# A change to a kernel

A Trainium2 kernel in Tile. Each change is traced through the code before it is run; then its result is given, and at the end why.

## The inputs

From the reference program:

~~~python
D_MODEL = 1024
BATCH = 1
SEQ = 256
DEPTH = 2
DN_HEADS = 8
DN_DK = 128
DN_DV = 128
DN_CONV = 4
DN_CHUNK = 64
SB_HEADS = 8
SB_DH = 64
SB_BLOCK = 128
D_FF = 3584
N_EXPERTS = 8
TOP_K = 2
MOE_BLOCK = 128
EPS = 1e-6
N_DENSE = (DEPTH + 1) // 2
N_MOE = DEPTH // 2
N_BRANCH = 2
DN_QK = DN_HEADS * DN_DK
DN_V = DN_HEADS * DN_DV
SB_W = SB_HEADS * SB_DH
_WIDTHS = (2 * DN_QK + DN_V, DN_V, DN_HEADS, DN_HEADS, SB_W, SB_W, SB_W, N_BRANCH * D_MODEL)
IN_COLS = sum(_WIDTHS)
SPLIT_AT = tuple(int(s) for s in np.cumsum(_WIDTHS)[:-1])
kernel_name = "hybrid_deltanet_stickbreaking_moe_adaln"
_drawn_inputs = setup_inputs
def setup_inputs(seed: int = 0) -> dict:
    key = jax.random.key(seed)
    ks = jax.random.split(key, 26)
    f32 = jnp.float32
    def nrm(k, shape, scale):
        return jax.random.normal(k, shape, f32) * scale
    L = DEPTH
    dt = jnp.exp(jax.random.uniform(ks[9], (L, DN_HEADS), f32, math.log(1e-3), math.log(1e-1)))
    return {
        "x": nrm(ks[0], (BATCH, SEQ, D_MODEL), 1.0),
        "c": nrm(ks[1], (BATCH, D_MODEL), 1.0),
        "ada_w": nrm(ks[2], (L, D_MODEL, 6 * D_MODEL), 0.5 * D_MODEL ** -0.5),
        "ada_b": nrm(ks[3], (L, 6 * D_MODEL), 0.02),
        "norm_mix": 1.0 + nrm(ks[4], (L, D_MODEL), 0.05),
        "norm_ffn": 1.0 + nrm(ks[5], (L, D_MODEL), 0.05),
        "w_in": nrm(ks[6], (L, D_MODEL, IN_COLS), D_MODEL ** -0.5),
        "conv_w": nrm(ks[7], (L, DN_CONV, 2 * DN_QK + DN_V), DN_CONV ** -0.5),
        "dn_a_log": jnp.log(jax.random.uniform(ks[8], (L, DN_HEADS), f32, 1.0, 16.0)),
        "dn_dt_bias": dt + jnp.log(-jnp.expm1(-dt)),
        "dn_out_norm": 1.0 + nrm(ks[10], (L, DN_DV), 0.05),
        "w_up_dn": nrm(ks[11], (L, DN_V, D_MODEL), DN_V ** -0.5),
        "w_up_sb": nrm(ks[12], (L, SB_W, D_MODEL), SB_W ** -0.5),
        "w_out": nrm(ks[13], (L, D_MODEL, D_MODEL), D_MODEL ** -0.5),
        "ffn_w1": nrm(ks[14], (N_DENSE, D_MODEL, D_FF), D_MODEL ** -0.5),
        "ffn_w3": nrm(ks[15], (N_DENSE, D_MODEL, D_FF), D_MODEL ** -0.5),
        "ffn_w2": nrm(ks[16], (N_DENSE, D_FF, D_MODEL), D_FF ** -0.5),
        "router_w": nrm(ks[17], (N_MOE, D_MODEL, N_EXPERTS), D_MODEL ** -0.5),
        "router_b": nrm(ks[18], (N_MOE, N_EXPERTS), 0.01),
        "moe_w1": nrm(ks[19], (N_MOE, N_EXPERTS, D_MODEL, D_FF), D_MODEL ** -0.5),
        "moe_w3": nrm(ks[20], (N_MOE, N_EXPERTS, D_MODEL, D_FF), D_MODEL ** -0.5),
        "moe_w2": nrm(ks[21], (N_MOE, N_EXPERTS, D_FF, D_MODEL), D_FF ** -0.5),
        "final_norm": 1.0 + nrm(ks[22], (D_MODEL,), 0.05),
    }
def setup_inputs(seed=0):
    import zlib
    import numpy as np
    out = dict(_drawn_inputs(seed))
    spreads = {}
    factors = {'norm_mix': 2.989, 'dn_out_norm': 5.083, 'router_b': 32.734, 'norm_ffn': 4.529}
    for name, (base, spread) in spreads.items():
        noise = np.random.default_rng([zlib.crc32(name.encode()), seed]).standard_normal(out[name].shape)
        drawn = base * np.exp(spread * noise) if base else spread * noise
        out[name] = __import__('jax').numpy.asarray(drawn.astype(out[name].dtype))
    for name, factor in factors.items():
        out[name] = (out[name] * factor).astype(out[name].dtype)
    return out
~~~

## The kernel

This version passes the check below. Parts that the changes do not touch are left out, as marked.

~~~python
from collections import deque
from contextlib import ExitStack, contextmanager
from itertools import chain
import numpy as np
import concourse.bass as bass
import concourse.tile as tile
from concourse import mybir
from concourse._compat import with_exitstack
F32 = mybir.dt.float32
F32R = mybir.dt.float32r
BF16 = mybir.dt.bfloat16
I32 = mybir.dt.int32
U32 = mybir.dt.uint32
AF = mybir.ActivationFunctionType
ALU = mybir.AluOpType
AX = mybir.AxisListType
P = 128
S = 256
D = 1024
KC = D // P
H = 8
HP = H // 2
CH = 64
NCH = S // CH
DEPTH = 2
DFF = 3584
NE = 8
SBH = 8
SBD = 64
EPS = 1e-6
NEG = -1e30
C_K, C_V, C_Z, C_BA, C_SQ, C_SK, C_SV, C_GD, C_GS = 1024, 2048, 3072, 4096, 4112, 4624, 5136, 5648, 6672
CST = {}
def constants():
    cols, at = [], 0
    def put(name, a):
        nonlocal at
        CST[name] = (at, at + a.shape[1])
        at += a.shape[1]
        cols.append(a.astype(np.float32))
    p = np.arange(P)[:, None]
    j = np.arange(P)[None, :]
    c = p % CH
    e = np.arange(CH)[None, :]
    put("ident", p == j)
    put("t64", c <= e)
    put("sl", e < c)
    for k in range(6):
        put(f"m{k}", ((c >> (k + 1)) == (e >> (k + 1))) & ((c >> k) & 1 == 1) & ((e >> k) & 1 == 0))
    put("i64", c == e)
    put("tril", p >= j)
    put("before", p < j)
    put("iota", np.broadcast_to(j, (P, P)))
    CST["kept"] = (0, at)
    tri = np.where(p < j, 0.0, NEG)
    put("mask", np.concatenate([tri, np.zeros((P, P)), tri], axis=1))
    return np.ascontiguousarray(np.concatenate(cols, axis=1))
_CST = constants()
@with_exitstack
def trunk_kernel(
    ctx: ExitStack,
    tc: tile.TileContext,
    x_in, c_in, ada_w, ada_b, norm_mix, norm_ffn, w_in, conv_w, dn_a_log, dn_dt_bias, dn_out_norm,
    w_up_dn, w_up_sb, w_out, ffn_w1, ffn_w3, ffn_w2, router_w, router_b, moe_w1, moe_w3, moe_w2,
    final_norm, cst_in, out, tap=lambda name, ap: None, stop=None,
):
    nc = tc.nc
    V, A, G, T = nc.vector, nc.scalar, nc.gpsimd, nc.tensor
    pc = ctx.enter_context(tc.tile_pool(name="pc", bufs=1))
    pw = ctx.enter_context(tc.tile_pool(name="pw", bufs=1))
    fixed = dict(raw=3, hi=3, lo=3, sm=28)
    phase_m = dict(r8=4, r4=2, f8=6, f4=6, t2=6, i2=5, s2=4)
    banks_m = dict(g=2, s=2, a=3, v=1)
    phase_f = dict(raw2=3, hi2=3, lo2=3, r8=2, f4=4, t2=4, t2r=4)
    phase_b = dict(raw2=4, hi2=2, lo2=2, r4=6, f8=1, f4=2, t2=5, t2r=4, gt=2, xn=2, pe=2, pte=2)
    pools = dict(raw=pw, hi=pw, lo=pw, sm=pc)
    bufs = dict(fixed)
    uid = [0]
    def mk(tag, shape, dt=F32):
        uid[0] += 1
        import sys
        fr=sys._getframe(1)
        while fr.f_code.co_name in ('bank','sm'): fr=fr.f_back
        return pools[tag].tile(shape, dt, tag=tag, name=f"{tag}_{fr.f_code.co_name}{fr.f_lineno}_{uid[0]}", bufs=bufs[tag])
    turn = {}
    def ring(kind):
        own = bufs[kind + "2"] if kind + "2" in pools else 0
        i = turn.get(kind, 0)
        turn[kind] = (i + 1) % (bufs[kind] + own)
        return kind if i < bufs[kind] else kind + "2"
    @contextmanager
    def phase(name, tags, banks):
        with (
            tc.tile_pool(name=name, bufs=1, reuse_waits="tile") as pool,
            tc.tile_pool(name=name + "p", bufs=1, space=bass.MemoryType.PSUM, reuse_waits="tile") as pp,
        ):
            for t, n in tags.items():
                pools[t], bufs[t] = pool, n
            for t, n in banks.items():
                pools[t], bufs[t] = pp, n
            turn.clear()
            yield
        for t in tags:
            del pools[t]
    def bank(tag):
        return mk(tag, [P, 512])
    def sm(shape, dt=F32):
        n = int(np.prod(shape[1:]))
        t = mk("sm", [P, 16], dt)
        r = t[:, :n]
        if len(shape) == 3:
            r = r.rearrange("p (a b) -> p a b", b=shape[2])
        return r
    csil = pc.tile([P, KC], F32, tag="csil", name="csil")
    nc.scalar.dma_start(csil, c_in[0].rearrange("(k p) -> p k", p=P))
    A.activation(csil, csil, AF.Silu)
    kept = CST["kept"][1]
    cst = pc.tile([P, kept], F32, tag="cst", name="cst")
    nc.scalar.dma_start(cst, cst_in[:, 0:kept])
    C = {k: cst[:, a:b] for k, (a, b) in CST.items() if b <= kept}
    ident = C["ident"]
    ones = pc.tile([P, P], F32, tag="ones", name="ones")
    G.memset(ones, 1.0)
    identb = pc.tile([P, P], BF16, tag="identb", name="identb")
    maskb = pc.tile([P, 3 * P], BF16, tag="maskb", name="maskb")
    A.copy(identb, ident)
    x = pc.tile([P, 2, D], F32, tag="x", name="x")
    nc.scalar.dma_start(x, x_in[0].rearrange("(b p) d -> p b d", p=P))
    cols = [pc.tile([P, 80], F32, tag=f"cols{l}", name=f"cols{l}") for l in range(DEPTH)]
    convc = [pc.tile([P, 4, 24], F32, tag=f"conv{l}", name=f"conv{l}") for l in range(DEPTH)]
    hrow = pc.tile([P, 2, 2 * H], F32, tag="hrow", name="hrow")
    def setup(l):
        if l == 0:
            mask = mk("t2", [P, 512])[:, : 3 * P]
            nc.scalar.dma_start(mask, cst_in[:, kept : kept + 3 * P])
            A.copy(maskb, mask)
        rows = mk("t2", [P, 512])[:, :P]
        G.memset(rows, 0.0)
        nc.scalar.dma_start(rows[0:48, :], ada_b[l].rearrange("(r p) -> r p", p=P))
        nc.scalar.dma_start(rows[48:56, :], norm_mix[l].rearrange("(r p) -> r p", p=P))
        nc.scalar.dma_start(rows[56:64, :], norm_ffn[l].rearrange("(r p) -> r p", p=P))
        nc.scalar.dma_start(rows[64:65, :], dn_out_norm[l : l + 1, :])
        rows2 = mk("t2", [P, 512])[:, :P]
        G.memset(rows2, 0.0)
        nc.scalar.dma_start(rows2[0:96, :], conv_w[l].rearrange("j (r p) -> (j r) p", p=P))
        ps = bank("a")
        T.transpose(ps[:, 0:P], rows, ident)
        T.transpose(ps[:, P : 2 * P], rows2, ident)
        A.copy(cols[l], ps[:, 0:80])
        A.copy(convc[l], ps[:, P : P + 96].rearrange("p (j r) -> p j r", r=24))
        nc.scalar.dma_start(hrow[:, l, 0:H], dn_dt_bias[l : l + 1, :].partition_broadcast(P))
        nc.scalar.dma_start(hrow[:, l, H : 2 * H], dn_a_log[l : l + 1, :].partition_broadcast(P))
    modc = [pc.tile([P, 48], F32, tag=f"mod{l}", name=f"mod{l}") for l in range(DEPTH)]
    def ada_unit(l, m, acc, q):
        raw = mk("raw", [P, 2048])
        rv = raw.rearrange("p (k n) -> p k n", n=D)
        nc.sync.dma_start(
            rv, ada_w[l, 256 * q : 256 * q + 256, m * D : (m + 1) * D].rearrange("(k p) n -> p k n", p=P)
        )
        for k in range(2):
            s = csil[:, 2 * q + k : 2 * q + k + 1]
            if q == 0 and k == 0:
                V.tensor_scalar(acc, rv[:, k, :], s, None, ALU.mult)
            else:
                V.scalar_tensor_tensor(acc, rv[:, k, :], s, acc, ALU.mult, ALU.add)
    def ada_end(l, m, acc):
        ps = bank("a")
        for j in range(KC):
            T.matmul(ps[:, j : j + 1], acc[:, j * P : (j + 1) * P], ones[:, 0:1], start=True, stop=True)
        V.tensor_add(modc[l][:, m * KC : (m + 1) * KC], ps[:, 0:KC], cols[l][:, m * KC : (m + 1) * KC])
    ada_todo = []
    def ada_queue(l, mods):
        for m in mods:
            acc = []
            for q in range(4):
                def unit(l=l, m=m, q=q, acc=acc):
                    if q == 0:
                        acc.append(mk("f4", [P, D]))
                    ada_unit(l, m, acc[0], q)
                    if q == 3:
                        ada_end(l, m, acc[0])
                ada_todo.append(unit)
    def ada_tick(n=1):
        for _ in range(n):
            if ada_todo:
                ada_todo.pop(0)()
    awc = [pc.tile([P, 2, KC], F32, tag=f"aw{l}", name=f"aw{l}") for l in range(DEPTH)]
    def rsqrt(v, shape):
        n = int(np.prod(shape[1:]))
        y, a, b = sm([P, n]), sm([P, n]), sm([P, n])
        V.tensor_scalar(y.bitcast(I32), v.bitcast(I32), -0.5, 1597463007.0, ALU.mult, ALU.add)
        for _ in range(3):
            V.tensor_mul(a, y, y)
            V.scalar_tensor_tensor(b, a, -0.5, v, ALU.mult, ALU.mult)
            V.scalar_tensor_tensor(y, b, 1.5, y, ALU.add, ALU.mult)
        return y
    def load(src, kc, n):
        raw = mk(ring("raw"), [P, 2048])
        rv = raw[:, : kc * n].rearrange("p (k n) -> p k n", n=n)
        nc.sync.dma_start(rv, src)
        return rv
    def split(part, kc, n):
        hi = mk(ring("hi"), [P, 1024], F32R)
        lo = mk(ring("lo"), [P, 1024], F32R)
        hv = hi[:, : kc * n].rearrange("p (k n) -> p k n", n=n)
        lv = lo[:, : kc * n].rearrange("p (k n) -> p k n", n=n)
        A.copy(hv, part)
        V.tensor_sub(lv, part, hv.bitcast(F32))
        return hv, lv
    pieces = deque()
    def fill(n):
        for _ in range(n):
            while pieces and next(pieces[0], pieces) is pieces:
                pieces.popleft()
    def drain(gens):
        for g in gens:
            for _ in g:
                pass
    def until(g):
        while g in pieces:
            fill(1)
    def gemm_t(src, kc, n, act, each):
        xh, xl = act
        rv = load(src.rearrange("(k p) n -> p k n", p=P), kc, n)
        for b0 in range(n // 256):
            ps = bank("g")
            pv = ps.rearrange("p (b t) -> p b t", t=S)
            for b in range(2):
                cb = 2 * b0 + b
                hv, lv = split(rv[:, :, cb * P : (cb + 1) * P], kc, P)
                for k in range(kc):
                    T.matmul(pv[:, b, :], hv[:, k, :], xh[:, k, :], start=(k == 0), stop=False)
                for k in range(kc):
                    T.matmul(pv[:, b, :], hv[:, k, :], xl[:, k, :], start=False, stop=False)
                for k in range(kc):
                    T.matmul(pv[:, b, :], lv[:, k, :], xh[:, k, :], start=False, stop=(k == kc - 1))
                if b == 0:
                    yield
            each(b0, pv)
            yield
    def gemm_n(src, act, each):
        xh, xl = act
        rv = load(src.rearrange("(k p) n -> p k n", p=P), KC, 256)
        parts = [split(rv[:, 4 * q : 4 * q + 4, :], 4, 256) for q in range(2)]
        ps = bank("g")
        pv = ps.rearrange("p (b t) -> p b t", t=256)
        for b in range(2):
            w = slice(b * P, (b + 1) * P)
            for q, (hv, lv) in enumerate(parts):
                for i in range(4):
                    k = 4 * q + i
                    T.matmul(pv[:, b, :], xh[:, k, w], hv[:, i, :], start=(k == 0), stop=False)
                    T.matmul(pv[:, b, :], xl[:, k, w], hv[:, i, :], start=False, stop=False)
                for i in range(4):
                    k = 4 * q + i
                    T.matmul(pv[:, b, :], xh[:, k, w], lv[:, i, :], start=False, stop=(k == KC - 1))
            if b == 0:
                yield
        each(pv)
        yield
    ssp = pc.tile([P, 2, 4], F32, tag="ssp", name="ssp")
    def sumsq(b, w, part):
        junk = mk("t2", [P, 512])[:, : w.stop - w.start]
        A.activation(junk, x[:, b, w], AF.Square, accum_out=ssp[:, b, part : part + 1])
    def inv_rms(parts):
        v, y, t, h = sm([P, 2]), sm([P, 2]), sm([P, 2]), sm([P, 2])
        V.tensor_reduce(v, ssp[:, :, 0:parts], AX.X, ALU.add)
        V.tensor_scalar(v, v, 1.0 / D, EPS, ALU.mult, ALU.add)
        V.tensor_scalar(y.bitcast(I32), v.bitcast(I32), -0.5, 1597463007.0, ALU.mult, ALU.add)
        V.tensor_scalar(h, v, -0.5, None, ALU.mult)
        cols = [slice(b, b + 1) for b in range(2)]
        for _ in range(3):
            for c in cols:
                V.scalar_tensor_tensor(t[:, c], y[:, c], h[:, c], y[:, c], ALU.mult, ALU.mult)
            for c in cols:
                V.scalar_tensor_tensor(y[:, c], t[:, c], 1.5, y[:, c], ALU.add, ALU.mult)
        return y
    def unit_rows(parts):
        r = inv_rms(parts)
        xn = []
        for b in range(2):
            t = mk("f4", [P, D])
            V.tensor_scalar(t, x[:, b, :], r[:, b : b + 1], None, ALU.mult)
            xn.append(t)
        return xn
    def scales(l, first):
        m_sc, w0 = (1, 48) if first else (4, 56)
        aw = awc[l][:, 0 if first else 1]
        V.scalar_tensor_tensor(
            aw, modc[l][:, m_sc * KC : (m_sc + 1) * KC], 1.0, cols[l][:, w0 : w0 + KC], ALU.add, ALU.mult
        )
        return aw
    def normed(l, first, xn):
        scales(l, first)
        m_sh = 0 if first else 3
        hh = mk("r8", [P, KC, S], F32R)
        hl = mk("r8", [P, KC, S], F32R)
        for g in range(KC // 2):
            ps = bank("a")
            pv = ps.rearrange("p (k t) -> p k t", t=S)
            for k in range(2):
                for b in range(2):
                    kc = 2 * g + k
                    T.transpose(pv[:, k, b * P : (b + 1) * P], xn[b][:, kc * P : (kc + 1) * P], ident)
            h32 = mk("t2", [P, 512]).rearrange("p (k t) -> p k t", t=S)
            affine(hh[:, 2 * g : 2 * g + 2, :], hl[:, 2 * g : 2 * g + 2, :], h32, pv, l, 0 if first else 1, m_sh, 2 * g)
        return hh, hl
    def affine(hi, lo, h32, pv, l, i, m_sh, kc0):
        for k in range(2):
            aw = awc[l][:, i, kc0 + k : kc0 + k + 1]
            sh = modc[l][:, m_sh * KC + kc0 + k : m_sh * KC + kc0 + k + 1]
            A.activation(hi[:, k, :], pv[:, k, :], AF.Identity, bias=sh, scale=aw)
            V.tensor_scalar(h32[:, k, :], pv[:, k, :], aw, sh, ALU.mult, ALU.add)
        V.tensor_sub(lo, h32, hi.bitcast(F32))
    def narrow_weights(src, n):
        raw = mk("t2", [P, 512])[:, : KC * n].rearrange("p (k n) -> p k n", n=n)
        nc.scalar.dma_start(raw, src.rearrange("(k p) n -> p k n", p=P))
        w = mk(ring("hi"), [P, 1024], F32R)
        G.memset(w.bitcast(F32), 0.0)
        wv = w.rearrange("p (k n) -> p k n", n=P)
        A.copy(wv[:, :, 0:n], raw)
        V.tensor_sub(wv[:, :, n : 2 * n], raw, wv[:, :, 0:n].bitcast(F32))
        return wv
    def narrow(wv, n, act):
        ps = bank("a")
        for i, part in enumerate(act):
            for k in range(KC):
                T.matmul(ps[:, 0:S], wv[:, k, :], part[:, k, :], start=(i == 0 and k == 0), stop=(i == 1 and k == KC - 1))
        t = mk("t2", [P, 512])
        A.copy(t[0 : 2 * n, 0:S], ps[0 : 2 * n, 0:S])
        ps = bank("a")
        for b in range(2):
            T.transpose(ps[:, 2 * n * b : 2 * n * (b + 1)], t[0 : 2 * n, b * P : (b + 1) * P], ident[0 : 2 * n, 0 : 2 * n])
        return ps[:, 0 : 4 * n].rearrange("p (b h n) -> p b n h", b=2, h=2)
    def gate_rows(l, m):
        gt = mk("gt" if "gt" in pools else "f4", [P, D])
        for j in range(2):
            ps = bank("a")
            dg = mk("t2", [P, 4, P])
            V.tensor_tensor(
                dg, ident.unsqueeze(1).broadcast_to([P, 4, P]),
                modc[l][:, m * KC + 4 * j : m * KC + 4 * j + 4].unsqueeze(2).broadcast_to([P, 4, P]), ALU.mult,
            )
            T.matmul(ps, ones, dg.rearrange("p k n -> p (k n)"), start=True, stop=True)
            A.copy(gt[:, j * 512 : (j + 1) * 512], ps)
        return gt
    def mixer(l, act, wba, router=None):
        wl = w_in[l]
        ba = pc.tile([P, 2, 16], F32, tag="ba", name=f"ba{l}")
        V.tensor_reduce(ba, narrow(wba, 16, act), AX.X, ALU.add)
        bg = pc.tile([P, 2, 16], F32, tag="bg", name=f"bg{l}")
        e0, e1, e2 = sm([P, 2, H]), sm([P, 2, H]), sm([P, 2, H])
        A.activation(e0, ba[:, :, 0:H], AF.Exp, scale=-1.0)
        V.tensor_scalar(e0, e0, 1.0, None, ALU.add)
        V.reciprocal(bg[:, :, 0:H], e0)
        nega = sm([P, H])
        A.activation(nega, hrow[:, l, H : 2 * H], AF.Exp)
        V.tensor_tensor(e1, ba[:, :, H : 2 * H], hrow[:, l, 0:H].unsqueeze(1).broadcast_to([P, 2, H]), ALU.add)
        A.activation(e2, e1, AF.Abs)
        A.activation(e2, e2, AF.Exp, scale=-1.0)
        A.activation(e2, e2, AF.Ln, bias=1.0)
        V.scalar_tensor_tensor(e1, e1, 0.0, e2, ALU.max, ALU.add)
        V.scalar_tensor_tensor(
            bg[:, :, H : 2 * H], e1, -1.0, nega.unsqueeze(1).broadcast_to([P, 2, H]), ALU.mult, ALU.mult
        )
        hs = pc.tile([P, 6, HP, NCH], F32, tag="hs", name=f"hs{l}")
# ... lines 367 to 408 left out
        elast = pc.tile([P, NCH, H], F32, tag="elast", name=f"elast{l}")
# ... lines 410 to 423 left out
        def conv(pv, base, out):
# ... lines 425 to 430 left out
            for b in range(2):
                i = base + b
                for j in (2, 1, 0):
                    s = 3 - j
                    V.scalar_tensor_tensor(
                        dst[:, b, s:], src[:, b, : S - s], cw[:, j, i : i + 1], dst[:, b, s:], ALU.mult, ALU.add
                    )
            A.activation(
# ... lines 439 to 444 left out
        def natural(ct):
            ps = bank("v")
            pn = ps.rearrange("p (n d) -> p n d", d=P)
            for n in range(NCH):
                T.transpose(pn[:, n, :], ct[:, n].rearrange("p h c -> p (h c)"), ident)
            return pn
        def inv_norm(ct):
            sqr = mk("t2", [P, NCH, P])
            A.activation(sqr, ct.rearrange("p n h c -> p n (h c)"), AF.Square)
            ps = bank("s")
            for n in range(NCH):
                T.matmul(ps[:, n : n + 1], sqr[:, n, :], ones[:, 0:1], start=True, stop=True)
            v = sm([P, NCH])
            V.tensor_scalar(v, ps[:, 0:NCH], EPS, None, ALU.add)
            return rsqrt(v, [P, NCH])
        def on_k(p, pv):
            ct = mk("t2", [P, NCH, 2, CH])
            conv(pv, 8 + 2 * p, ct)
            rk = inv_norm(ct)
            pn = natural(ct)
            V.tensor_tensor(kn[:, p], pn, rk.unsqueeze(2).broadcast_to([P, NCH, P]), ALU.mult)
            ps = bank("v")
            for n in range(NCH):
                T.transpose(ps[:, n * P : (n + 1) * P], kn[:, p, n, :], ident)
            A.copy(kT[:, p].rearrange("p n h c -> p (n h c)"), ps)
        def on_q(p, pv):
            ct = qT[:, p]
            conv(pv, 2 * p, ct)
            rq = inv_norm(ct)
            V.tensor_scalar(rqs[:, p], rq, float(P**-0.5), None, ALU.mult)
        def on_v(p, pv):
            ct = mk("t2", [P, NCH, 2, CH])
            conv(pv, 16 + 2 * p, ct)
            pn = natural(ct)
            V.tensor_tensor(vb[:, p], pn, beta[:, p].unsqueeze(2).broadcast_to([P, NCH, P]), ALU.mult)
# ... lines 480 to 482 left out
        def proj(base, u, each):
            yield from gemm_t(wl[:, base + 256 * u : base + 256 * u + 256], KC, 256, act, lambda _, pv: each(u, pv))
        def z_unit(u):
            yield from proj(C_Z, u, lambda u, pv: A.activation(zs[:, 2 * u : 2 * u + 2, :], pv, AF.Silu))
            ada_tick()
        def sq_unit(u):
            if u == 0:
                late["sqk"] = mk("f8", [P, 8, S])
            yield from proj(
                C_SQ, u,
                lambda u, pv: A.activation(late["sqk"][:, 2 * u : 2 * u + 2, :], pv, AF.Copy, scale=SBD**-0.5),
            )
        def sk_unit(u):
            yield from proj(C_SK, u, lambda u, pv: A.copy(late["sqk"][:, 4 + 2 * u : 6 + 2 * u, :], pv))
        def sv_unit(u):
            yield from gemm_n(wl[:, C_SV + 256 * u : C_SV + 256 * u + 256], act,
                              lambda pv: A.copy(sv[:, :, 256 * u : 256 * u + 256], pv))
# ... lines 500 to 506 left out
        def inner(f, src, dec, dst):
            pv = bank("a").rearrange("p (i e) -> p i e", e=CH)
            for i in range(8):
                q, n = 2 * f + i // NCH, i % NCH
                for hp in range(2):
                    o = slice(hp * CH, hp * CH + CH)
                    T.matmul(pv[o, i, :], kT[:, q, n, hp, :], src[:, q, n, hp, :], start=True, stop=True)
            V.tensor_tensor(dst[:, 8 * f : 8 * f + 8], pv, dec[:, 8 * f : 8 * f + 8], ALU.mult)
        def inner_q():
            for f in range(2):
                inner(f, qT, du, qk)
                for p in (2 * f, 2 * f + 1):
                    V.tensor_tensor(qT[:, p], qT[:, p], er[:, p], ALU.mult)
                    V.tensor_tensor(kn[:, p], kn[:, p], egl[:, p].unsqueeze(2).broadcast_to([P, NCH, P]), ALU.mult)
                yield
# ... lines 522 to 524 left out
        def blocks(lhsT, rhs):
            pv = bank("a").rearrange("p (i e) -> p i e", e=CH)
            for i in range(8):
                for hp in range(2):
                    o = slice(hp * CH, hp * CH + CH)
                    T.matmul(pv[o, i, :], lhsT[o, i, :], rhs[o, i, :], start=True, stop=True)
            return pv
        def inverse(f):
            hf = slice(8 * f, 8 * f + 8)
# ... lines 534 to 557 left out
        def stick():
            sq, sk = late["sqk"][:, 0:4], late["sqk"][:, 4:8]
            rows = [slice(hp * SBD, hp * SBD + SBD) for hp in range(2)]
            for q0 in (0, 2):
# ... lines 562 to 584 left out
                for at, t in heads:
                    V.scalar_tensor_tensor(t, at, 0.0, t, ALU.max, ALU.add)
                yield
                for i, (at, t) in enumerate(heads):
# ... lines 589 to 606 left out
        def gs_unit(u):
            if u == 0:
                late["ms"] = mk("f8", [P, KC, S])
            yield from proj(
                C_GS, u, lambda u, pv: A.copy(late["ms"][:, 2 * u : 2 * u + 2, :], pv)
            )
            ada_tick()
        def gd_unit(u):
            if u == 0:
                late["gd"] = mk("f8", [P, KC, S])
            yield from proj(
                C_GD, u, lambda u, pv: A.activation(late["gd"][:, 2 * u : 2 * u + 2, :], pv, AF.Tanh, scale=0.5)
            )
            ada_tick()
        def up_sb_unit(u):
            def each(b0, pv):
                ms = late["ms"][:, 4 * u + 2 * b0 : 4 * u + 2 * b0 + 2, :]
                V.scalar_tensor_tensor(ms, ms, 1.0, pv, ALU.add, ALU.mult)
            yield from gemm_t(w_up_sb[l][:, 512 * u : 512 * u + 512], 4, 512, (oh, ol), each)
            ada_tick()
        def side():
            st, gs = stick(), chain.from_iterable(gs_unit(u) for u in range(4))
            for _ in st:
                yield
                if next(gs, gs) is not gs:
                    yield
            yield from gs
            for u in range(4):
                ms = late["ms"][:, 2 * u : 2 * u + 2, :]
                A.activation(ms, ms, AF.Tanh, scale=0.5)
# ... lines 637 to 658 left out
        for n in range(NCH):
# ... lines 660 to 694 left out
            ss, v, s2 = sm([P, HP]), sm([P, HP]), sm([P, HP])
            V.tensor_reduce(ss, sqr, AX.X, ALU.add)
            V.tensor_mul(s2, rqs[:, :, n], rqs[:, :, n])
            V.scalar_tensor_tensor(v, ss, 1.0 / P, s2, ALU.mult, ALU.mult)
            V.tensor_scalar(v, v, EPS, None, ALU.add)
            rr = rsqrt(v, [P, HP])
            V.tensor_mul(rr, rr, rqs[:, :, n])
# ... lines 702 to 708 left out
            V.scalar_tensor_tensor(
                of, pT.rearrange("p (h c) -> p h c", c=CH), cols[l][:, 64:65], zs[:, :, tw], ALU.mult, ALU.mult
            )
            A.copy(th[:, :, tw], of)
# ... lines 713 to 721 left out
        for u in range(4):
            def on_dn(_, pv, u=u):
                w = slice(2 * u, 2 * u + 2)
                V.scalar_tensor_tensor(gd[:, w, :], gd[:, w, :], 1.0, pv, ALU.add, ALU.mult)
                V.tensor_add(ms[:, w, :], ms[:, w, :], gd[:, w, :])
                A.activation(mh[:, w, :], ms[:, w, :], AF.Copy, scale=0.5)
                V.scalar_tensor_tensor(
                    ml[:, w, :], ms[:, w, :], 0.5, mh[:, w, :].bitcast(F32), ALU.mult, ALU.subtract
                )
            drain([gemm_t(w_up_dn[l][:, 256 * u : 256 * u + 256], KC, 256, (th, tl), on_dn)])
            ada_tick()
        tap(f"mh{l}", mh.bitcast(F32))
        for u in range(4):
            def on_out(pv, u=u):
                w = slice(256 * u, 256 * u + 256)
                t = mk("t2", [P, 2, 256])
                for b in range(2):
                    V.tensor_mul(t[:, b], pv[:, b], gt[:, w])
                for b in range(2):
                    V.tensor_add(x[:, b, w], x[:, b, w], t[:, b])
                    sumsq(b, w, u)
                if router:
                    router.columns(u)
            if router and u == 0:
                router.begin()
            drain([gemm_n(w_out[l][:, 256 * u : 256 * u + 256], (mh, ml), on_out)])
            ada_tick()
        tap(f"xm{l}", x)
    def ffn(l, j, act):
        gt = gate_rows(l, 5)
        acc = [[bank("a") for _ in range(2)] for _ in range(2)]
        NF = DFF // 256
        for f in range(NF):
# ... lines 755 to 759 left out
            def on3(_, pv):
                V.tensor_mul(sl, sl, pv)
                A.copy(gh, sl)
                V.tensor_sub(gl, sl, gh.bitcast(F32))
            drain([gemm_t(ffn_w3[j][:, w], KC, 256, act, on3)])
            rv = load(ffn_w2[j][w, :].rearrange("(k p) n -> p k n", p=P), 2, D)
            for k in range(2):
                hv, lv = split(rv[:, k : k + 1, :], 1, D)
                for b in range(2):
                    tw = slice(b * P, (b + 1) * P)
                    for nb in range(2):
                        nw = slice(512 * nb, 512 * nb + 512)
                        first, last = f == 0 and k == 0, f == NF - 1 and k == 1
                        T.matmul(acc[b][nb], gh[:, k, tw], hv[:, 0, nw], start=first, stop=False)
                        T.matmul(acc[b][nb], gh[:, k, tw], lv[:, 0, nw], start=False, stop=False)
                        T.matmul(acc[b][nb], gl[:, k, tw], hv[:, 0, nw], start=False, stop=last)
            ada_tick(2)
        for b in range(2):
            for nb in range(2):
                nw = slice(512 * nb, 512 * nb + 512)
                t = mk("t2", [P, 512])
                V.tensor_mul(t, acc[b][nb], gt[:, nw])
                V.tensor_add(x[:, b, nw], x[:, b, nw], t)
                sumsq(b, nw, nb)
        tap(f"xf{l}", x)
    rb = pc.tile([P, NE], F32, tag="rb", name="rb")
    rw = pc.tile([P, 2, KC, NE], F32, tag="rw", name="rw")
    rt = pc.tile([P, 6, 2, NE], F32, tag="rt", name="rt")
    class Router:
        def __init__(self, l, j):
            nc.scalar.dma_start(rb, router_b[j : j + 1, :].partition_broadcast(P))
            nc.scalar.dma_start(rw[:, 0], router_w[j].rearrange("(k p) n -> p k n", p=P))
            self.l = l
        def begin(self):
# ... lines 794 to 796 left out
            for k in range(KC):
                sh = modc[self.l][:, 3 * KC + k : 3 * KC + k + 1]
                T.matmul(ps[0:NE, 0:1], rw[:, 0, k, :], sh, start=(k == 0), stop=(k == KC - 1))
            c, dg = sm([P, 1]), sm([P, NE])
# ... lines 801 to 804 left out
            V.tensor_add(rb, rb, ps[:, 0:NE])
            self.acc = bank("s")
        def columns(self, g):
            ps = bank("a")
            pv = ps.rearrange("p (k t) -> p k t", t=S)
            for k in range(2):
                kc = 2 * g + k
                for b in range(2):
                    T.transpose(pv[:, k, b * P : (b + 1) * P], x[:, b, kc * P : (kc + 1) * P], ident)
            xt = mk("t2", [P, 512])
            A.copy(xt, ps)
            for k in range(2):
                T.matmul(
                    self.acc[0:NE, 0:S], rw[:, 1, 2 * g + k, :], xt[:, k * S : (k + 1) * S],
                    start=(g == 0 and k == 0), stop=(g == KC // 2 - 1 and k == 1),
                )
        def end(self, r):
            t = mk("t2", [P, 512])
            A.copy(t[0:NE, 0:S], self.acc[0:NE, 0:S])
            ps = bank("a")
            for b in range(2):
                T.transpose(ps[:, b * NE : (b + 1) * NE], t[0:NE, b * P : (b + 1) * P], ident[0:NE, 0:NE])
            for b in range(2):
                V.scalar_tensor_tensor(
                    rt[:, 0, b], ps[:, b * NE : (b + 1) * NE], r[:, b : b + 1], rb, ALU.mult, ALU.add
                )
    def route():
# ... lines 832 to 843 left out
        ps = bank("a")
# ... lines 845 to 850 left out
        den = sm([P, 2])
        V.tensor_reduce(den, wgt, AX.X, ALU.add)
        V.reciprocal(den, den)
        V.tensor_tensor(wgt, wgt, den.unsqueeze(2).broadcast_to([P, 2, 2]), ALU.mult)
        V.tensor_tensor(wt, eq, wgt[:, :, 0:1].broadcast_to([P, 2, NE]), ALU.mult)
        V.tensor_tensor(tmp, tmp, wgt[:, :, 1:2].broadcast_to([P, 2, NE]), ALU.mult)
        V.tensor_add(wt, wt, tmp)
        return oa, wt, pos
    def fullest(oa):
        ps = bank("a")
        T.matmul(ps[:, 0:NE], ones, oa[:, 0, :], start=True, stop=False)
        T.matmul(ps[:, 0:NE], ones, oa[:, 1, :], start=False, stop=True)
        most = pc.tile([P, 1], F32, tag="most", name="most")
        mosti = pc.tile([P, 1], I32, tag="mosti", name="mosti")
        V.tensor_reduce(most, ps[:, 0:NE], AX.X, ALU.max)
        V.tensor_copy(mosti, most)
        return mosti
    def experts(l, j, xnh, xnl, oa, wt, pos, fm, beside, gated, fold):
        pes = {}
        def gather(e0):
# ... lines 871 to 874 left out
                    V.tensor_scalar(
                        pe[:, b, e, :], C["iota"], pos[:, b, e0 + e : e0 + e + 1], oa[:, b, e0 + e : e0 + e + 1],
                        ALU.is_equal, ALU.mult,
                    )
            parts = [[mk("r4", [P, KC, P], F32R) for _ in range(2)] for _ in range(2)]
            for e in range(2):
                gath[e0 + e] = parts[e]
            for g in range(KC // 2):
                ps = bank("a")
                pv = ps.rearrange("p (k t) -> p k t", t=2 * P)
                for k in range(2):
                    kc = 2 * g + k
                    n = 0
                    for b in range(2):
                        for src in (xnh, xnl):
                            T.matmul(
                                pv[:, k, :], src[:, b, kc * P : (kc + 1) * P],
                                pe[:, b].rearrange("p e s -> p (e s)"),
                                start=(n == 0), stop=(n == 3),
                            )
                            n += 1
                h32 = mk("t2", [P, 512]).rearrange("p (k t) -> p k t", t=2 * P)
                k2 = slice(2 * g, 2 * g + 2)
                for k in range(2):
                    aw = awc[l][:, 1, 2 * g + k : 2 * g + k + 1]
                    sh = modc[l][:, 3 * KC + 2 * g + k : 3 * KC + 2 * g + k + 1]
                    A.activation(h32[:, k, :], pv[:, k, :], AF.Identity, bias=sh, scale=aw)
                for e in range(2):
                    gh, gl = parts[e]
                    t = h32[:, :, e * P : (e + 1) * P]
                    A.copy(gh[:, k2, :], t)
                    V.tensor_sub(gl[:, k2, :], t, gh[:, k2, :].bitcast(F32))
        def halves(src, kc, n):
            rv = load(src.rearrange("(k p) n -> p k n", p=P), kc, n)
            for i in range(2):
                yield split(rv[:, i * kc // 2 : (i + 1) * kc // 2, :], kc // 2, n)
        def up(wsrc, xh, xl):
            ps = bank("g")
            for u in range(2):
                for i, (hv, lv) in enumerate(halves(wsrc[512 * u : 512 * u + 512, :], 4, 512)):
                    k0 = 4 * u + 2 * i
                    for k in range(2):
                        T.matmul(ps, xh[:, k0 + k, :], hv[:, k, :], start=(k0 + k == 0), stop=False)
                        T.matmul(ps, xl[:, k0 + k, :], hv[:, k, :], start=False, stop=False)
                    for k in range(2):
                        T.matmul(ps, xh[:, k0 + k, :], lv[:, k, :], start=False, stop=(k0 + k == KC - 1))
            return ps
        NF = DFF // 512
        st = {}
        def begin(e):
            ps = bank("a")
            for b in range(2):
                T.matmul(
                    ps[:, S : S + 1], pes[e // 2][:, b, e % 2, :].bitcast(F32), wt[:, b, e : e + 1],
                    start=(b == 0), stop=(b == 1),
                )
            for b in range(2):
                T.transpose(ps[:, b * P : (b + 1) * P], pes[e // 2][:, b, e % 2, :].bitcast(F32), ident)
            pte = mk("pte", [P, S], F32R)
            A.copy(pte, ps[:, 0:S])
            ws = sm([P, 1])
            V.tensor_copy(ws, ps[:, S : S + 1])
            st[e] = (pte, ws, [bank("a"), bank("a")])
        def hidden(e, f):
            w = slice(512 * f, 512 * f + 512)
            xh, xl = gath[e]
            p1 = up(moe_w1[j, e][:, w], xh, xl)
            s1 = mk("t2", [P, 512])
            A.activation(s1, p1, AF.Silu)
            yield
            p3 = up(moe_w3[j, e][:, w], xh, xl)
            V.tensor_mul(s1, s1, p3)
            yield s1
        def turned(s1):
            pg = bank("a")
            for k in range(4):
                T.transpose(pg[:, k * P : (k + 1) * P], s1[:, k * P : (k + 1) * P], ident)
            gh = mk("t2r", [P, 512], F32R)
            gl = mk("t2r", [P, 512], F32R)
            A.copy(gh, pg)
            V.tensor_sub(gl, pg, gh.bitcast(F32))
            return gh, gl
        def down(e, f, gh, gl):
            ye = st[e][2]
            for u in range(2):
                r0 = 512 * f + 256 * u
                for i, (hv, lv) in enumerate(halves(moe_w2[j, e][r0 : r0 + 256, :], 2, D)):
                    kk = 2 * u + i
                    gs = slice(kk * P, (kk + 1) * P)
                    first, last = f == 0 and kk == 0, f == NF - 1 and kk == 3
                    for nb in range(2):
                        nw = slice(512 * nb, 512 * nb + 512)
                        T.matmul(ye[nb], gh[:, gs], hv[:, 0, nw], start=first, stop=False)
                        T.matmul(ye[nb], gl[:, gs], hv[:, 0, nw], start=False, stop=False)
                    for nb in range(2):
                        nw = slice(512 * nb, 512 * nb + 512)
                        T.matmul(ye[nb], gh[:, gs], lv[:, 0, nw], start=False, stop=last)
        def finish(e):
            pte, ws, ye = st.pop(e)
            yh = mk("f4", [P, D], F32R)
            yl = mk("f4", [P, D], F32R)
            for nb in range(2):
                nw = slice(512 * nb, 512 * nb + 512)
                A.activation(yh[:, nw], ye[nb], AF.Copy, scale=ws)
                V.scalar_tensor_tensor(yl[:, nw], ye[nb], ws, yh[:, nw].bitcast(F32), ALU.mult, ALU.subtract)
            for b in range(2):
                for nb in range(2):
                    nw = slice(512 * nb, 512 * nb + 512)
                    ps = bank("a")
                    T.matmul(ps, pte[:, b * P : (b + 1) * P], yh[:, nw], start=True, stop=False)
                    T.matmul(ps, pte[:, b * P : (b + 1) * P], yl[:, nw], start=False, stop=True)
                    if e == 0:
                        A.copy(fm[:, b, nw], ps)
                    elif beside and e == NE - 1:
                        gated(b, nb, ps, True)
                    else:
                        V.tensor_add(fm[:, b, nw], fm[:, b, nw], ps)
            if beside and e == NE - 2:
                fold(False)
        gath = {}
        gather(0)
        late = None
        for e in range(NE):
            begin(e)
            for f in range(NF):
                h = hidden(e, f)
                next(h)
                if late:
                    g = turned(late[2])
                s1 = next(h)
                if late:
                    down(late[0], late[1], *g)
                    if late[1] == NF - 1:
                        finish(late[0])
                late = (e, f, s1)
                if beside and e == 0 and f == 1:
                    beside()
                if e % 2 == 1 and f == 3 and e < NE - 1:
                    gather(e + 1)
        g = turned(late[2])
        down(late[0], late[1], *g)
        finish(late[0])
    def moe(l, j, r):
        oa, wt, pos = route()
        xnh = mk("xn", [P, 2, D], F32R)
        xnl = mk("xn", [P, 2, D], F32R)
        r1 = sm([P, 2])
        V.tensor_copy(r1[:, 0:1], r[:, 0:1])
        V.scalar_tensor_tensor(r1[:, 1:2], oa[:, 1, 0:1], 0.0, r[:, 1:2], ALU.mult, ALU.add)
        for b in range(2):
            A.activation(xnh[:, b, :], x[:, b, :], AF.Copy, scale=r[:, b : b + 1])
            V.scalar_tensor_tensor(
                xnl[:, b, :], x[:, b, :], r1[:, b : b + 1], xnh[:, b, :].bitcast(F32), ALU.mult, ALU.subtract
            )
        fm = mk("f8", [P, 2, D])
        late = {}
        def beside():
            late["gt"] = gate_rows(l, 5)
            late["fn"] = mk("gt", [P, D])
            nc.scalar.dma_start(late["fn"], final_norm.unsqueeze(0).partition_broadcast(P))
            late["most"] = fullest(oa)
        def gated(b, h, src, last):
            w = slice(512 * h, 512 * h + 512)
            t = mk("t2", [P, 512])
            V.tensor_mul(t, src, late["gt"][:, w])
            V.tensor_add(x[:, b, w], x[:, b, w], t)
            if last:
                sumsq(b, w, h)
        def fold(last):
            for b in range(2):
                for h in range(2):
                    gated(b, h, fm[:, b, 512 * h : 512 * h + 512], last)
        experts(l, j, xnh, xnl, oa, wt, pos, fm, beside, gated, fold)
        many = nc.values_load(late["most"][0:1, 0:1], min_val=0, max_val=S)
        with tc.If(many > P):
            V.tensor_scalar(pos, pos, float(-P), None, ALU.add)
            experts(l, j, xnh, xnl, oa, wt, pos, fm, None, gated, fold)
            fold(True)
        return late["fn"]
    with phase("m0", phase_m, banks_m):
        setup(0)
        ada_queue(0, [1, 0])
        ada_tick(4)
        for b in range(2):
            for h in range(2):
                sumsq(b, slice(512 * h, 512 * h + 512), h)
        ada_tick(2)
        xn = unit_rows(2)
        ada_tick(2)
        wba = narrow_weights(w_in[0][:, C_BA : C_BA + 16], 16)
        act = normed(0, True, xn)
        tap("h0", act[0].bitcast(F32))
        setup(1)
        ada_queue(0, [2, 3, 4, 5])
        mixer(0, act, wba)
        ada_tick(99)
    with phase("f0", phase_f, dict(g=3, a=5)):
        ada_queue(1, range(6))
        ffn(0, 0, normed(0, False, unit_rows(4)))
        ada_tick(99)
    if stop == "l0":
        nc.sync.dma_start(out[0].rearrange("(b p) d -> p b d", p=P), x)
        return
    with phase("m1", phase_m, banks_m):
        wba = narrow_weights(w_in[1][:, C_BA : C_BA + 16], 16)
        router = Router(1, 0)
        mixer(1, normed(1, True, unit_rows(2)), wba, router)
        rms = inv_rms(4)
        router.end(rms)
    with phase("e1", phase_b, dict(g=2, a=6)):
        fn = moe(1, 0, rms)
        r = inv_rms(2)
        for b in range(2):
            V.scalar_tensor_tensor(x[:, b, :], x[:, b, :], r[:, b : b + 1], fn, ALU.mult, ALU.mult)
            nc.sync.dma_start(out[0].rearrange("(b p) d -> p b d", p=P)[:, b, :], x[:, b, :])
_INS = [
    "x", "c", "ada_w", "ada_b", "norm_mix", "norm_ffn", "w_in", "conv_w", "dn_a_log", "dn_dt_bias", "dn_out_norm",
    "w_up_dn", "w_up_sb", "w_out", "ffn_w1", "ffn_w3", "ffn_w2", "router_w", "router_b", "moe_w1", "moe_w3",
    "moe_w2", "final_norm",
]
_OUTS = [((1, S, D), "float32")]
def kernel(**inputs):
    import concourse.bacc as _bacc
    from concourse.bass_utils import run_bass_kernel_spmd as _run
    nc = _bacc.Bacc("TRN2", target_bir_lowering=False, num_devices=1)
    arrays, args = {}, []
    for name in _INS:
        a = np.ascontiguousarray(inputs[name])
        arrays[f"in_{name}_dram"] = a
        args.append(nc.dram_tensor(f"in_{name}_dram", a.shape, mybir.dt.from_np(a.dtype), kind="ExternalInput").ap())
    arrays["in_cst_dram"] = _CST
    args.append(nc.dram_tensor("in_cst_dram", _CST.shape, F32, kind="ExternalInput").ap())
    for i, (shape, dtype) in enumerate(_OUTS):
        dt = mybir.dt.from_np(np.dtype(dtype))
        args.append(nc.dram_tensor(f"out_{i}_dram", shape, dt, kind="ExternalOutput").ap())
    with tile.TileContext(nc) as tc:
        trunk_kernel(tc, *args)
    r = _run(nc, [arrays], core_ids=[0])
    return r.results[0]["out_0_dram"]
~~~

## The check

Each version is built for the chip and then run in the instruction-level simulator with its race detector on. The run must end, and the outputs must be finite and agree with the reference within bounds. A version can fail by a data race, a semaphore race, a deadlock, NaN or inf, wrong values, a read of memory that it has not written, or a refusal by the build. The simulator fills memory that was never written with NaN and refuses most reads of bytes that still belong to an earlier tile. Tile gives a tile its slot at its first write; tiles of one tag take their slots in the order in which the code first writes them, while other ready work may be reordered; a deadlock over slots is found when the kernel is built.

## Change 1, to the kernel above

~~~diff
--- before.py
+++ after.py
@@ -151,12 +151,15 @@
         nc.scalar.dma_start(hrow[:, l, 0:H], dn_dt_bias[l : l + 1, :].partition_broadcast(P))
         nc.scalar.dma_start(hrow[:, l, H : 2 * H], dn_a_log[l : l + 1, :].partition_broadcast(P))
     modc = [pc.tile([P, 48], F32, tag=f"mod{l}", name=f"mod{l}") for l in range(DEPTH)]
-    def ada_unit(l, m, acc, q):
+    def ada_load(l, m, q):
         raw = mk("raw", [P, 2048])
         rv = raw.rearrange("p (k n) -> p k n", n=D)
         nc.sync.dma_start(
             rv, ada_w[l, 256 * q : 256 * q + 256, m * D : (m + 1) * D].rearrange("(k p) n -> p k n", p=P)
         )
+        return rv
+    def ada_unit(l, m, acc, q):
+        rv = ada_load(l, m, q)
         for k in range(2):
             s = csil[:, 2 * q + k : 2 * q + k + 1]
             if q == 0 and k == 0:
@@ -168,6 +171,20 @@
         for j in range(KC):
             T.matmul(ps[:, j : j + 1], acc[:, j * P : (j + 1) * P], ones[:, 0:1], start=True, stop=True)
         V.tensor_add(modc[l][:, m * KC : (m + 1) * KC], ps[:, 0:KC], cols[l][:, m * KC : (m + 1) * KC])
+    def ada_direct(l, m):
+        ps = bank("a")
+        for q in range(4):
+            rv = ada_load(l, m, q)
+            for k in range(2):
+                kc = 2 * q + k
+                for j in range(KC):
+                    T.matmul(
+                        ps[:, kc * KC + j : kc * KC + j + 1], rv[:, k, j * P : (j + 1) * P], csil[:, kc : kc + 1],
+                        start=True, stop=True,
+                    )
+        md = modc[l][:, m * KC : (m + 1) * KC]
+        V.tensor_reduce(md, ps[:, 0 : KC * KC].rearrange("p (k j) -> p j k", j=KC), AX.X, ALU.add)
+        V.tensor_add(md, md, cols[l][:, m * KC : (m + 1) * KC])
     ada_todo = []
     def ada_queue(l, mods):
         for m in mods:
@@ -1052,15 +1069,14 @@
             fold(True)
         return late["fn"]
     with phase("m0", phase_m, banks_m):
-        setup(0)
-        ada_queue(0, [1, 0])
-        ada_tick(4)
         for b in range(2):
             for h in range(2):
                 sumsq(b, slice(512 * h, 512 * h + 512), h)
-        ada_tick(2)
+        setup(0)
+        ada_queue(0, [1])
+        ada_tick(4)
         xn = unit_rows(2)
-        ada_tick(2)
+        ada_direct(0, 0)
         wba = narrow_weights(w_in[0][:, C_BA : C_BA + 16], 16)
         act = normed(0, True, xn)
         tap("h0", act[0].bitcast(F32))
~~~

### Trace

1. The diff, in order.
   - `ada_load` is split out of `ada_unit`. It makes the tag `raw` tile [P, 2048], issues the sync DMA and returns `rv`.
   - `ada_unit` calls it. Its arithmetic is unaltered.
   - `ada_direct(l, m)` is new. It takes one tag `a` bank, four `raw` tiles and 64 one-column matmuls over `csil`, then a `tensor_reduce` and a `tensor_add` into `modc[l]`.
   - In phase `m0` the four `sumsq` calls (tag `t2`, tile `ssp`) move ahead of `setup(0)`.
   - `ada_queue(0, [1, 0])` becomes `ada_queue(0, [1])`. The `ada_tick(4)` stays, the two `ada_tick(2)` calls go, and `ada_direct(0, 0)` follows `unit_rows(2)`.

2. The `ada_load` split. Names: `raw`, `rv`, `ada_w`, `D`, `nc` are all visible where the function is defined. `mk` uses the caller's frame only for a name. For l=0, m=0, q=3 the source rows are 768..1023 and the columns 0..1023; `(k p) n -> p k n` gives [128, 2, 1024], matching `rv`. `ada_unit` receives the same view as before, so its first trip (`q == 0 and k == 0`, plain multiply) and later trips behave alike.

3. Operands of the new matmuls. `rv[:, k, j * P : (j + 1) * P]` is [128, 128] fp32 in SBUF and `csil[:, kc : kc + 1]` is [128, 1] fp32 in SBUF. The output `ps[:, kc * KC + j : ...]` is [128, 1] fp32 in PSUM, inside one bank. The two operand dtypes agree, and a single-column moving operand is well within the size limits.

4. Do the numbers mean the same product? `csil` is loaded by `(k p) -> p k`, so column kc, partition p holds silu(c[128*kc + p]). `rv[p, k, n]` holds row 256q + 128k + p = 128*(2q+k) + p, and kc = 2q + k.
   - First trip: q=0, k=0, j=0, kc=0, writes column 0: the sum over rows 0..127 of w[row, i]·s[row], for output i in 0..127.
   - Middle: q=1, k=1, j=5, kc=3, writes column 29: rows 384..511, outputs 640..767.
   - Last: q=3, k=1, j=7, kc=7, writes column 63: rows 896..1023, outputs 896..1023.

   Row chunk and vector chunk match on every trip. Partition i of column j in `modc` is output 128j + i, which is the layout that `ada_end` also produced from `acc[:, j * P : (j + 1) * P]` against a column of ones.

5. Do 64 groups with `start=True` in one bank destroy each other? The Trainium skill's page on PSUM states that a first matmul clears the written bits of the whole bank in the quadrants touched, not the data, and that trouble comes when a second start interrupts a group that still has to accumulate. Here each group is one matmul with `start=True, stop=True` to its own column; none returns to an earlier column. A bit cleared after the value was written leaves the value readable. All 64 values stand.

6. The reduce. `ps[:, 0 : 64].rearrange("p (k j) -> p j k", j=KC)` has shape [128, 8, 8], with j stepping 1 and k stepping 8. `AX.X` reduces the innermost dim, k, so entry j sums columns j, 8+j, ..., 56+j. Those are exactly the eight row chunks of output block j. The destination `md` is [128, 8] at columns 0..7 of `modc[0]`. VectorE takes one PSUM input and writes SBUF fp32, so the access is legal, and columns 0..63 have all been written before it. The following `tensor_add` reads `md` and `cols[0][:, 0:8]` from SBUF, in place at equal addresses.

7. Who writes the inputs before they are read? `csil` is written by the DMA and then the Silu activation at the top. `cols[0]` is written by `A.copy(cols[l], ps[:, 0:80])` in `setup(0)`, which the code places before `ada_tick(4)` and `ada_direct`. Tile tracks the cross-engine dependencies: DMA into `rv` to TensorE, TensorE into `ps` to VectorE, ScalarE into `cols[0]` to VectorE. The VectorE pair on `md` is a same-engine read-after-write, which the Vector page warns is not safe through the pipeline alone; Tile generates those semaphores from the access history of the tile `md` belongs to.

8. Slots of `raw`. There are three, and `raw2` is not open in `m0`. `ada_tick(4)` takes four tiles and `ada_direct` four more. Could the fifth wait on something that itself waits on it? The readers of tiles 1 to 4 are VectorE multiplies for m=1, which need only `csil` and `acc`. Within `ada_direct`, tile q's readers are 16 matmuls into a bank already allocated at its first write; none needs tile q+3. Each slot drains on its own, so no cycle forms there.

9. Slots of tag `a`, three banks. In order: `setup(0)`, `ada_end(0, 1)`, `ada_direct`, then four in `normed`. The `ada_direct` bank stays live over four loads and is freed by the reduce. `normed`'s first bank can reuse the one from `setup(0)`, whose readers are two ScalarE copies. Its `affine` reads `modc` shift columns 0..7, which depend on `ada_direct`, which comes earlier in every tag's order. No backward wait appears.

10. The moved `sumsq`. It reads `x`, loaded by `nc.scalar.dma_start(x, ...)` earlier, and writes `ssp`, a tile created before the phases. Four `junk` tiles fill `t2` slots 1 to 4; `mask` and `rows` take 5 and 6; `rows2` waits for a `junk` slot. That is freed by an activation that is earlier on ScalarE and waits only for `x`. Can the ScalarE queue block itself, since `setup(0)` issues its DMAs there? The `x` DMA was issued on that queue before the activations, so it can complete while they wait. `unit_rows(2)` then reads parts 0 and 1, all four written.

11. The removed ticks. The old queue held 8 units, consumed 4 + 2 + 2. The new one holds 4, all consumed by `ada_tick(4)`, including `q == 3`, which runs `ada_end(0, 1)`. So `modc[0]` columns 8..15 are ready for `scales(0, True)`, and columns 0..7 come from `ada_direct` ahead of `normed`. Later `ada_queue(0, [2, 3, 4, 5])` starts from an empty list, as before. One `f4` accumulator fewer is taken; two `xn` tiles still fit in six slots.

12. Numerics and space. The sum of 1024 fp32 products is now split by 128-row chunks and finished on VectorE in fp32; only the rounding order shifts. No new tag or larger tile is introduced.

13. Weighing. No fault was found. The riskiest new access is the strided read of 64 single-column results from one bank. It is closed by `start=True, stop=True` on disjoint columns `kc * KC + j`, matched by `"p (k j) -> p j k"`. The forecast is that the version passes.

Verdict before the run: it passes the check (chance of passing: 95 in 100).

### Result

The version passed the check.

## Why change 1 passed

A near version read memory that it had not written, or went out of bounds:

~~~text
RuntimeError: Attempt to read data for sbuf tensor cols0_73 (id: 12) accessed memory that's uninitialized
~~~

From that version to this one:

~~~diff
--- before.py
+++ after.py
@@ -177,10 +177,13 @@
             rv = ada_load(l, m, q)
             for k in range(2):
+                kc = 2 * q + k
                 for j in range(KC):
                     T.matmul(
-                        ps[:, j : j + 1], rv[:, k, j * P : (j + 1) * P], csil[:, 2 * q + k : 2 * q + k + 1],
-                        start=(q == 0 and k == 0 and j == 0), stop=(q == 3 and k == 1),
+                        ps[:, kc * KC + j : kc * KC + j + 1], rv[:, k, j * P : (j + 1) * P], csil[:, kc : kc + 1],
+                        start=True, stop=True,
                     )
-        V.tensor_add(modc[l][:, m * KC : (m + 1) * KC], ps[:, 0:KC], cols[l][:, m * KC : (m + 1) * KC])
+        md = modc[l][:, m * KC : (m + 1) * KC]
+        V.tensor_reduce(md, ps[:, 0 : KC * KC].rearrange("p (k j) -> p j k", j=KC), AX.X, ALU.add)
+        V.tensor_add(md, md, cols[l][:, m * KC : (m + 1) * KC])
     ada_todo = []
     def ada_queue(l, mods):
@@ -1067,11 +1070,11 @@
         return late["fn"]
     with phase("m0", phase_m, banks_m):
-        ada_queue(0, [1])
-        ada_tick(4)
         for b in range(2):
             for h in range(2):
                 sumsq(b, slice(512 * h, 512 * h + 512), h)
+        setup(0)
+        ada_queue(0, [1])
+        ada_tick(4)
         xn = unit_rows(2)
-        setup(0)
         ada_direct(0, 0)
         wba = narrow_weights(w_in[0][:, C_BA : C_BA + 16], 16)
~~~

The easiest place to break was the order at the head of phase `m0`. `ada_tick(4)` with `ada_queue(0, [1])` runs all four units. The last, at `q == 3`, calls `ada_end(0, 1)`, which adds `cols[l][:, m * KC : (m + 1) * KC]`, columns 8 to 15 of `cols[0]`. Only `A.copy(cols[l], ps[:, 0:80])` inside `setup(0)` writes that tile. In this version `setup(0)` precedes the tick, so Tile sees a write and then a read and orders them.

The near version has the tick before `sumsq`, and `setup(0)` only after `unit_rows(2)`. Its read of `cols[0]` has no earlier writer in the code, so Tile has no read-after-write dependency to enforce. The message names `cols0_73` as uninitialized. It does not name the instruction; `ada_end(0, 1)` is the likely reader, since `ada_direct(0, 0)` comes after `setup(0)` in both versions. The deciding rule, write before read in code order, comes from the code and the check.

The sum rewritten in the same step is not that fault. The near form starts once on the first matmul in the bank and uses disjoint columns, an idiom that the Trainium skill's page on PSUM allows. Its values were not run to a result. Here, 64 single-matmul groups and a `tensor_reduce` depend on no carried bits.

The trace in hindsight. The forecast was right. Step 7 decided it: it places the write of `cols[0]` in `setup(0)` before `ada_tick(4)` and `ada_direct`; step 11 adds that `q == 3` runs `ada_end(0, 1)`. Step 13 ranked the 64-column read as riskiest, while the near run shows the order of `setup(0)` to be where a neighbour broke. Recounted: 4 × 2 × 8 = 64 matmuls, 16 per `raw` tile, 8 old units against 4, column 29 for kc=3 and j=5, and `t2` slots 4 + 2 before `rows2`. The pass settles, for the simulator, the slot questions of steps 8 to 10 and the values of steps 4 to 6. No chip run is shown.

To carry over. When setup calls are reordered against queued closures, follow each closure to its last unit and check that every tile it reads, here `cols[0]` in `ada_end`, is written earlier in code order.
